# A change to a kernel

A Trainium2 kernel in Tile. Each change is traced through the code before it is run; then its result is given, and at the end why.

## The inputs

From the reference program:

~~~python
D_MODEL = 1024
BATCH = 1
SEQ = 512
DEPTH = 1
SSD_EXPAND = 2
D_INNER = SSD_EXPAND * D_MODEL
SSD_HEAD_DIM = 64
SSD_HEADS = D_INNER // SSD_HEAD_DIM
SSD_GROUPS = 8
SSD_STATE = 128
SSD_CONV = 5
SSD_CHUNK = 128
CONV_DIM = D_INNER + 2 * SSD_GROUPS * SSD_STATE
ATTN_HEAD_DIM = 64
ATTN_Q_HEADS = D_MODEL // ATTN_HEAD_DIM
ATTN_KV_HEADS = 4
ATTN_WIDTH = ATTN_Q_HEADS * ATTN_HEAD_DIM
KV_WIDTH = ATTN_KV_HEADS * ATTN_HEAD_DIM
WINDOW = 128
BLOCK = 128
N_BUCKETS = 32
MAX_DISTANCE = 128
D_FF = 4 * D_MODEL
EPS = 1e-6
IN_SPLITS = (D_INNER, CONV_DIM, 2 * SSD_HEADS, ATTN_WIDTH, KV_WIDTH, KV_WIDTH, 2 * D_MODEL)
N_IN = sum(IN_SPLITS)
kernel_name = 'hybrid_ssd_swa_encoder'
_drawn_inputs = setup_inputs
def setup_inputs(seed: int = 0) -> dict:
    key = jax.random.key(seed)
    ks = jax.random.split(key, 24)
    f32 = jnp.float32
    nrm = lambda k, shape, s: jax.random.normal(k, shape, f32) * s
    gain = lambda k, shape: 1.0 + 0.05 * jax.random.normal(k, shape, f32)
    dt0 = jnp.exp(jax.random.uniform(ks[10], (DEPTH, 2, SSD_HEADS), f32, math.log(1e-3), math.log(1e-1)))
    return {
        'x': jax.random.normal(ks[0], (BATCH, SEQ, D_MODEL), f32),
        'pre_mix_norm': gain(ks[1], (DEPTH, D_MODEL)),
        'w_in': nrm(ks[2], (DEPTH, D_MODEL, N_IN), D_MODEL ** -0.5),
        'b_gate': nrm(ks[3], (DEPTH, 2 * D_MODEL), 0.1),
        'conv_w': nrm(ks[4], (DEPTH, SSD_CONV, 1, CONV_DIM), SSD_CONV ** -0.5),
        'conv_b': nrm(ks[5], (DEPTH, CONV_DIM), 0.02),
        'dt_bias': dt0 + jnp.log(-jnp.expm1(-dt0)),
        'a_log': jnp.log(jax.random.uniform(ks[6], (DEPTH, 2, SSD_HEADS), f32, 1.0, 16.0)),
        'd_skip': gain(ks[7], (DEPTH, SSD_HEADS)),
        'ssd_norm': gain(ks[8], (DEPTH, D_INNER)),
        'w_ssd_out': nrm(ks[9], (DEPTH, D_INNER, D_MODEL), D_INNER ** -0.5),
        'attn_sink': nrm(ks[11], (DEPTH, ATTN_Q_HEADS), 0.5),
        'rel_bias_table': nrm(ks[12], (N_BUCKETS, ATTN_Q_HEADS), 0.5),
        'w_attn_out': nrm(ks[13], (DEPTH, ATTN_WIDTH, D_MODEL), ATTN_WIDTH ** -0.5),
        'w_o': nrm(ks[14], (DEPTH, D_MODEL, D_MODEL), D_MODEL ** -0.5),
        'post_mix_norm': gain(ks[15], (DEPTH, D_MODEL)),
        'pre_mlp_norm': gain(ks[16], (DEPTH, D_MODEL)),
        'w_mlp_in': nrm(ks[17], (DEPTH, D_MODEL, D_FF), D_MODEL ** -0.5),
        'w_mlp_out': nrm(ks[18], (DEPTH, D_FF, D_MODEL), D_FF ** -0.5),
        'post_mlp_norm': gain(ks[19], (DEPTH, D_MODEL)),
    }
def setup_inputs(seed=0):
    import zlib
    import numpy as np
    out = dict(_drawn_inputs(seed))
    spreads = {}
    factors = {'d_skip': 3.011, 'attn_sink': 8.0, 'conv_b': 2.76}
    for name, (base, spread) in spreads.items():
        noise = np.random.default_rng([zlib.crc32(name.encode()), seed]).standard_normal(out[name].shape)
        drawn = base * np.exp(spread * noise) if base else spread * noise
        out[name] = __import__('jax').numpy.asarray(drawn.astype(out[name].dtype))
    for name, factor in factors.items():
        out[name] = (out[name] * factor).astype(out[name].dtype)
    return out
~~~

## The kernel

This version passes the check below. Parts that the changes do not touch are left out, as marked.

~~~python
import math
from collections import deque
from contextlib import ExitStack
import numpy as np
import concourse.bass as bass
import concourse.tile as tile
from concourse import mybir
F32 = mybir.dt.float32
F32R = mybir.dt.float32r
AF = mybir.ActivationFunctionType
ALU = mybir.AluOpType
AX = mybir.AxisListType
PSUM = bass.MemoryType.PSUM
DRAM = bass.MemoryType.DRAM
S, D = 512, 1024
NT = 4
EPS = 1e-6
NEG = -1.0e30
C_Z, C_X, C_B, C_C, C_DT = 0, 2048, 4096, 5120, 6144
C_Q, C_K, C_V, C_GS, C_GA = 6208, 7232, 7488, 7744, 8768
CHUNKS = (1, 0, 2, 3)
ORDER = "xxBCzz"
SLOTS, RAW, SPL, PP, AHEAD, SPARE = 73, 3, 3, 3, 4, 6
LO_MIX = "vp"
LO_DOWN = "p", "p", "p", "vp"
WARM = 6
JOIN = (0, 2, 4, 6)
DEFER, DEFER_BY = (3, 5), 9
WARM2 = 0
EARLY = 30000
NORM2 = 1, 0, 1
LO_V = "pvpvpvpv"
SCAN = dict(load=3, weigh=(-2, -0.5), states=(0, 1), prep=(0, 1.5, 3, 4.5), outs=(2.5, 5.5), rms=9, finish=12,
            x_flip=2, b_flip=2)
LAST = dict(SCAN, prep=(0, 1, 3, 4), outs=(2.5, 5.5), rms=8, finish=10)
HEADS = dict(scores=0, flip=2, values=3.5)
FETCH, STAGE = 2, 1
BUCKET_STARTS = (1, 2, 3, 4, 5, 6, 7, 8, 12, 16, 23, 32, 46, 64, 91)
def host_constants():
    i = np.arange(128)
    cst = np.zeros((128, 512), np.float32)
    cst[:, 0:128] = i[:, None] == i[None, :]
    cst[:, 128:256] = i[:, None] <= i[None, :]
    cst[:, 256:384] = i[:, None] >= i[None, :]
    cst[:, 384:512] = 1.0
    rel = np.arange(512) - 255
# ... lines 47 to 52 left out
class Slots:
    def __init__(self, pool, n, tags):
        self.pool, self.free, self.slot, self.n, self.tags = pool, deque(range(n)), {}, 0, tags
    def get(self, name, shape=(128, 512), dtype=F32):
        s = self.free.popleft()
        self.n += 1
        t = self.pool.tile(list(shape), dtype, tag=f"s{s}", name=f"{name}_{self.n}", bufs=1)
        self.tags[t.tensor.name] = f"s{s}", 1
        self.slot[id(t)] = (s, t)
        return t
    def put(self, *tiles):
        for t in tiles:
            self.free.append(self.slot.pop(id(t))[0])
class Planner:
    HOLD = 4000
    OVERLAP = {"ACT": 95, "DVE": 78, "POOL": 37, "PE": 0, "SP": 0}
    AFTER = {"ACT": 35, "DVE": 34, "POOL": 80, "PE": 53, "SP": 60}
    def __init__(self, instructions, tags, held=()):
# ... lines 71 to 74 left out
        self.depend()
        last = None
        for n, i in enumerate(self.ins):
            if self.eng[n] == "PE":
                last = n
# ... lines 80 to 82 left out
        self.cost = [self.duration(n) for n in range(len(self.ins))]
        self.kind = [self.matmul_kind(n) if e == "PE" else None for n, e in enumerate(self.eng)]
    def matmul_kind(self, n):
        i = self.ins[n]
        outs, ins = self.operands(i.outs), self.operands(i.ins)
        return ins[0].dtype == F32R, i.tile_size[1] == 64 and outs[0].ap[0][1] == 64
    @staticmethod
    def change(a, b):
        t = 0 if a is None or a[1] == b[1] else 190 if b[1] else 147
        return t + (87 if a is not None and b[0] and not a[0] else 0)
    def next_matmul(self, some, ready, t, kind):
        now = sorted(n for n in some if ready[n] <= t)
        first = now[0]
        if kind is None or self.kind[first] == kind:
            return first
        same = [n for n in now if self.kind[n] == kind]
        if not kind[0]:
            other = [n for n in now if not self.kind[n][0]]
            return (same or other or now)[0]
        held = lambda n: ready[n] + (0 if t < EARLY else 2 if self.ins[n].is_transpose else 1) * self.HOLD
        return same[0] if same and min(held(n) for n in now if self.kind[n] != kind) > t else first
    @staticmethod
    def operands(aps):
        return [b for a in aps if (b := getattr(a, "bass_ap", None)) is not None]
    @staticmethod
    def region(ap):
# ... lines 109 to 223 left out
    COLD, LEAD, TAIL = 5600, 1000, 1300
    def transfer(self, n):
        dst, src = self.operands(self.ins[n].outs)[0], self.operands(self.ins[n].ins)[0]
        size = 4 * math.prod(d[1] for d in dst.ap)
        rows = {"rrow": 70, "csT": 120, "csE": 100, "in_w_in": 270, "in_w_mlp_in": 270, "in_w_ssd_out": 270, "in_w_attn_out": 270}
        return size / rows.get(src.tensor.name.rsplit("_", 1)[0].rstrip("01234567") if src.tensor.name.startswith(("cs", "rrow")) else src.tensor.name, 100 if size < 2 ** 17 else 310)
# ... lines 230 to 242 left out
        for _ in self.ins:
# ... lines 244 to 294 left out
class Quantum:
    def __init__(self, chunks, run, release=None):
        self.chunks, self.run = chunks, run
        self.release = len(chunks) if release is None else release
class Trunk:
    def __init__(self, ctx, tc, ins, out, dbg=None):
# ... lines 301 to 304 left out
        pool = lambda name, **kw: ctx.enter_context(tc.tile_pool(name=name, bufs=1, **kw))
# ... lines 306 to 316 left out
    def name(self, s):
        self.n += 1
        return f"{s}_{self.n}"
    def show(self, key, ap):
        if key in self.dbg:
            self.nc.sync.dma_start(self.dbg[key], ap)
    def bank(self, tag, shape=(128, 512)):
        bufs = {"pp": PP, "ps": 8 - PP}[tag]
        t = self.pm.tile([128, 512], F32, tag=tag, name=self.name(tag), bufs=bufs)
        self.tags[t.tensor.name] = tag, bufs
        return t
    def const(self, name, shape, dtype=F32):
        return self.cp.tile(list(shape), dtype, tag=name, name=name)
    def tmp(self, tag, shape, bufs=2, dtype=F32):
        t = self.cp.tile(list(shape), dtype, tag=tag, name=self.name(tag), bufs=bufs)
        self.tags[t.tensor.name] = tag, bufs
        return t
    def bcast_row(self, dst, dram, n, off=0):
        src = bass.AP(tensor=dram.tensor, offset=dram.offset + off, ap=[[0, 128], [1, n]])
        self.nc.sync.dma_start(dst, src)
    def rsqrt_mean(self, out, ssq, n, eps=EPS):
        nc = self.nc
        if ssq.shape[-1] > out.shape[-1]:
            nc.gpsimd.tensor_tensor(out, ssq[:, 0:1], ssq[:, 1:2], op=ALU.add)
            ssq = out
        nc.gpsimd.tensor_scalar(out, ssq, 1.0 / n, eps, op0=ALU.mult, op1=ALU.add)
        w = out.shape[-1]
        nc.gpsimd.tensor_tensor(out, out, self.mhalf[:, 0:1].to_broadcast([128, w]), op=ALU.pow)
    def mm(self, out, lhsT, rhs, start, stop, more=False):
        self.nc.tensor.matmul(out, lhsT, rhs, start=start, stop=stop, skip_group_check=more)
    def tr(self, out, src):
        n = src.shape[0]
        self.nc.tensor.transpose(out, src, self.ident[:n, :n])
    def mm3(self, ps, a, b, first, last, more=False):
        self.mm(ps, a[0], b[0], first, False, more)
        self.mm(ps, a[0], b[1], False, False, more)
        self.mm(ps, a[1], b[0], False, last, more)
    def split(self, hi, lo, src, scale=None):
        nc = self.nc
        if scale is None:
            nc.scalar.copy(hi, src)
            nc.vector.tensor_tensor(lo, src, hi.bitcast(F32), op=ALU.subtract)
        else:
            nc.scalar.activation(hi, src, AF.Copy, scale=scale)
            nc.vector.scalar_tensor_tensor(lo, src, scale, hi.bitcast(F32), op0=ALU.mult, op1=ALU.subtract)
    def split_by(self, hi, lo, src, g):
        self.nc.scalar.activation(hi, src, AF.Copy, scale=g)
        self.nc.vector.scalar_tensor_tensor(lo, src, g, hi.bitcast(F32), op0=ALU.mult, op1=ALU.subtract)
    def at(self, q, fn):
        self.acts.setdefault(max(q, self.now), []).append(fn)
    def later(self, d, fn):
        self.at(self.now + 1 + d, fn)
    def add(self, *quanta):
        self.quanta.extend(quanta)
    def weight_parts(self):
        hi = self.wp.tile([128, 1024], F32R, tag="wh", name=self.name("wh"), bufs=SPL)
        self.tags[hi.tensor.name] = "wh", SPL
        lo = self.wp.tile([128, 1024], F32R, tag="wl", name=self.name("wl"), bufs=SPL)
        self.tags[lo.tensor.name] = "wl", SPL
        return hi, lo
    def chunk_raw(self, i):
        if len(self.chunks[i]) == 2:
            self.chunks[i][0]()
            return
        src, kk, n, _ = self.chunks[i]
        raw = self.wp.tile([128, 1024], F32, tag="wr", name=self.name("wr"), bufs=RAW)
        self.tags[raw.tensor.name] = "wr", RAW
        self.raw[i] = raw[:, :kk * n]
        self.nc.sync.dma_start(raw[:, :kk * n].rearrange("p (k n) -> p k n", k=kk), src)
    def chunk_split(self, i):
# ... lines 387 to 389 left out
        _, kk, n, eng = self.chunks[i]
        raw = self.raw.pop(i)
        m = kk * n
        hi = self.wp.tile([128, 1024], F32R, tag="wh", name=self.name("wh"), bufs=SPL)
# ... lines 394 to 401 left out
        lo = self.wp.tile([128, 1024], F32R, tag="wl", name=self.name("wl"), bufs=SPL)
# ... lines 403 to 425 left out
    def chain(self):
        plan = Planner(self.nc.cur_bb.bb.instructions, self.tags, self.late)
        info = mybir.DependencyInfo(mybir.DependencyClass.NoSync, mybir.DependencyReason.DATA)
        for order in plan.plan().values():
            for a, b in zip(order, order[1:]):
                self.tc.add_manual_dep(plan.ins[b], plan.ins[a].name, info, reason="planned order")
    def emit(self, q):
        while q in self.acts:
            for fn in self.acts.pop(q):
                fn()
# ... lines 436 to 454 left out
        def run(parts):
            ps = self.bank("pp")
            a = act()
            for k in range(nk):
                wh, wl = parts[k // 8]
                self.mm3(ps, (wh[:, k % 8], wl[:, k % 8]), a[k], k == 0, k == nk - 1)
                if k == nk // 2 - 1:
                    self.emit(self.now + 0.5)
            done(ps)
        return Quantum(chunks, run)
    def start(self):
        nc = self.nc
        get, put = self.slots.get, self.slots.put
# ... lines 468 to 481 left out
        for _ in range(WARM):
            self.mm(dummy[:, :128], self.zero, self.zero, True, True)
        self.x0, self.wv = {}, []
        def load_x(t):
            self.x0[t] = [get("x") for _ in range(2)]
            for j in range(2):
                nc.sync.dma_start(self.x0[t][j], self.d_x[0, t * 128:(t + 1) * 128, j * 512:(j + 1) * 512])
        def load_v(k0, k1):
            w = self.wp.tile([128, 1024], F32, tag="wr", name=self.name("wr"), bufs=RAW)
            self.tags[w.tensor.name] = "wr", RAW
            w = w[:, :(k1 - k0) * 320].rearrange("p (k n) -> p k n", n=320)
            for a, b, c in ((0, 256, C_V), (256, 320, C_DT)):
                nc.sync.dma_start(w[:, :, a:b], self.d_w_in[k0 * 128:k1 * 128, c:c + b - a].rearrange("(k p) n -> p k n", p=128))
            for k in range(k0, k1):
                hi, lo = (get("wv", (128, 320), F32R) for _ in range(2))
                nc.scalar.copy(hi, w[:, k - k0])
                (nc.vector if LO_V[k] == "v" else nc.gpsimd).tensor_tensor(lo, w[:, k - k0], hi.bitcast(F32), op=ALU.subtract)
                self.wv.append((hi, lo))
# ... lines 500 to 508 left out
        for _ in range(WARM2):
# ... lines 510 to 520 left out
    def norm_x(self, t):
        nc = self.nc
        get, put = self.slots.get, self.slots.put
# ... lines 524 to 531 left out
        for j in range(2):
            nc.vector.scalar_tensor_tensor(junk[j], x[j], r, self.gb[j], op0=ALU.mult, op1=ALU.mult)
            ps = self.bank("ps")
            for k in range(4):
                self.tr(ps[:, k * 128:(k + 1) * 128], junk[j][:, k * 128:(k + 1) * 128])
# ... lines 537 to 541 left out
    def later_constants(self):
        cst = self.const("cst", [128, 384])
        self.U, self.L, self.ones = (cst[:, i * 128:(i + 1) * 128] for i in range(3))
        self.UL = cst[:, :256].rearrange("p (d s) -> p d s", d=2)
        self.nc.sync.dma_start(cst, self.d_cst[:, 128:])
    def transpose_split(self, src, name, tag="ps"):
        ps = self.bank(tag)
        for t in range(NT):
            self.tr(ps[:, t * 128:(t + 1) * 128], src(t))
        hi, lo = self.slots.get(name, dtype=F32R), self.slots.get(name, dtype=F32R)
        self.split(hi, lo, ps)
        return hi, lo
    def scan_constants(self):
        nc = self.nc
        dsk = self.slots.get("dsk", (128, 32))
        self.bcast_row(dsk, self.d_d_skip, 32)
        self.dcol = self.const("dcol", [128, 16])
        for i in range(2):
            a = slice(i * 64, (i + 1) * 64)
            nc.vector.tensor_copy(self.dcol[a], dsk[a].rearrange("p (b u) -> p b u", u=2)[:, :, i])
        self.slots.put(dsk)
        self.ones_r = self.const("ones_r", [128, 128], F32R)
        nc.scalar.copy(self.ones_r, self.ones)
    def norm_rows(self, name):
        g = [self.slots.get(name) for _ in range(2)]
        for j in range(2):
            self.bcast_row(g[j], self.__dict__["d_" + name], 512, j * 512)
        return g
    def vectors(self):
        nc = self.nc
        get, put = self.slots.get, self.slots.put
# ... lines 573 to 580 left out
        self.cv = self.const("cv", [128, 232])
        ps = self.bank("ps")
        self.tr(ps[:, 0:112], v1[:112, :])
        self.tr(ps[:, 112:232], v2[:120, :])
        nc.scalar.activation(self.cv[:, :224], ps[:, :224], AF.Copy, scale=0.5)
        nc.scalar.copy(self.cv[:, 224:], ps[:, 224:232])
        put(v1, v2)
        self.wtap = lambda t, b: self.cv[:, t * 32 + b:t * 32 + b + 1]
# ... lines 589 to 592 left out
    def bias_rows(self):
        nc = self.nc
        get, put = self.slots.get, self.slots.put
        tab, hot = get("tab", (128, 16)), get("hot")
        nc.vector.memset(tab[32:33], NEG)
        nc.sync.dma_start(tab[:32], self.d_rel_bias_table)
        nc.sync.dma_start(hot[:33], self.d_hot)
        ps = self.bank("ps")
        self.mm(ps[:16, :], tab[:33], hot[:33], True, True)
        rows = get("rows")
        nc.vector.tensor_copy(rows[:16], ps[:16, :])
        self.brow = self.dp.tile([16, 512], F32, name="brow")
# ... lines 605 to 608 left out
    def v_quantum(self, some, after):
        nc = self.nc
        def run(_):
            ps = [self.bank("ps" if t else "pp") for t in some]
            for lowest in (False, True):
                for t, p in zip(some, ps):
                    tok = slice(t * 128, (t + 1) * 128)
                    for a, b in ((0, 1),) if lowest else ((0, 0), (1, 0)):
                        if (t, a, b) == ((some[0], 1, 0) if len(some) == 1 else NORM2):
                            for u in after:
                                self.norm_x(u)
                        for k in range(8):
                            self.mm(p[:, :320], self.h[k][a][:, tok], self.wv[k][b], a + b + k == 0, b == 1 and k == 7)
            for t, p in zip(some, ps):
                if t % 2 == 0:
                    self.V.append(self.slots.get("V", (128, 2, 256)))
                nc.scalar.copy(self.V[t // 2][:, t % 2], p[:, :256])
                nc.vector.tensor_tensor(self.dtv[:, t], p[:, 256:320], self.dt_bias[:, 0], op=ALU.add)
            if t == 3:
                for a in self.wv:
                    self.slots.put(*a)
                self.dt_math()
        return Quantum([], run)
    def dt_math(self):
        nc = self.nc
        get, put = self.slots.get, self.slots.put
        bias = self.dt_bias
        self.tables = [get("tables", (128, 2, 4, 64)) for _ in range(3)]
        self.ncs = self.tables[2][:, 0]
        self.dt, self.cs, self.dec, self.coef = (self.tables[i // 2][:, i % 2] for i in range(4))
        v = self.dtv
        e, r, s2, p, al = [get("dtw", (128, 4, 64)) for _ in range(5)]
        w = v, e, r, s2, p, al
        nc.scalar.activation(e, v, AF.Abs)
        nc.scalar.activation(e, e, AF.Exp, scale=-1.0)
        nc.vector.tensor_scalar(r, e, 2.0, None, op0=ALU.add)
        nc.vector.reciprocal(r, r)
        nc.vector.tensor_tensor(e, e, r, op=ALU.mult)
        nc.vector.tensor_tensor(s2, e, e, op=ALU.mult)
        nc.vector.tensor_scalar(p, s2, 1.0 / 19, None, op0=ALU.mult)
        for n in (17, 15, 13, 11, 9, 7, 5, 3):
            nc.vector.scalar_tensor_tensor(p, p, 1.0 / n, s2, op0=ALU.add, op1=ALU.mult)
        nc.vector.scalar_tensor_tensor(p, p, 1.0, e, op0=ALU.add, op1=ALU.mult)
        nc.vector.tensor_scalar(v, v, 0.0, None, op0=ALU.max)
        nc.vector.scalar_tensor_tensor(self.dt, p, 2.0, v, op0=ALU.mult, op1=ALU.add)
        nc.scalar.activation(bias[:, 1], bias[:, 1], AF.Exp)
        nc.vector.scalar_tensor_tensor(al, self.dt, -1.0, bias[:, 1].unsqueeze(1).to_broadcast([128, 4, 64]),
                                       op0=ALU.mult, op1=ALU.mult)
        def sums():
            pc = self.bank("ps")
            pc3 = pc[:, :256].rearrange("p (c h) -> p c h", c=4)
            self.mm(pc3[:, :, 0:32], self.U, al[:, :, 0:32], True, True)
            self.mm(pc3[:, :, 32:64], self.L, al[:, :, 32:64], True, True)
            pt = self.bank("ps")
            self.mm(pt[:, :256], self.ones, al, True, True)
            nc.vector.tensor_copy(self.cs, pc3)
            nc.vector.tensor_scalar(self.ncs, self.cs, -1.0, None, op0=ALU.mult)
            pt3 = pt[:, :256].rearrange("p (c h) -> p c h", c=4)
            nc.scalar.activation(self.dec, pt3, AF.Exp)
            nc.vector.tensor_tensor(self.coef, pt3, self.cs, op=ALU.subtract)
            nc.scalar.activation(self.coef, self.coef, AF.Exp)
            nc.vector.tensor_tensor(self.coef, self.coef, self.dt, op=ALU.mult)
            put(*w)
        def rows():
            px = self.bank("ps")
            for a in range(2):
                self.tr(px[:, a * 128:(a + 1) * 128], self.cs[:, 2 * a:2 * a + 2].rearrange("p c h -> p (c h)"))
            csr, cse = get("csr", (128, 256)), get("cse", (128, 256))
            nc.vector.tensor_copy(csr, px[:, :256])
            nc.scalar.activation(cse, px[:, :256], AF.Exp)
            self.csT = self.dp.tile([64, 512], F32, name="csT")
            self.csE = self.dp.tile([64, 512], F32, name="csE")
            for dst, src in ((self.csT, csr), (self.csE, cse)):
                for c in range(2):
                    nc.sync.dma_start(dst.rearrange("h (a c t) -> c h a t", a=2, c=2)[c],
                                      src[c * 64:(c + 1) * 64].rearrange("h (a t) -> h a t", a=2))
            put(csr, cse)
            self.show("dt", self.dt)
            self.show("cs", self.cs)
        self.later(5, sums)
        self.later(6, rows)
    def kv_quanta(self):
        nc = self.nc
        get = self.slots.get
        self.KH, self.KL, self.V = [], [], []
        def k_done(ps):
            for j in range(2):
                a = slice(j * 64, j * 64 + 64)
                b = slice(64 - j * 64, 128 - j * 64)
                KH, KL = get("KH", dtype=F32R), get("KL", dtype=F32R)
                nc.scalar.copy(KH[a], ps[a])
                nc.vector.tensor_tensor(KL[a], ps[a], KH[a].bitcast(F32), op=ALU.subtract)
                nc.scalar.copy(KH[b], ps[a])
                nc.scalar.copy(KL[b], KL[a].bitcast(F32))
                self.KH.append(KH)
                self.KL.append(KL)
        hh = lambda: self.h
        return [self.cm(self.d_w_in, C_K + 128 * i, hh, k_done) for i in range(2)]
    def backward(self, ap):
        return ap.rearrange("p (n t) -> p n t", t=128)[:, :, ::-1]
    def q_quantum(self, i):
        nc = self.nc
        blocks = lambda ap: ap.rearrange("p (n t) -> p n t", t=128)
        def done(ps):
            for u in range(2):
                a = slice(u * 64, u * 64 + 64)
                b = slice(64 - u * 64, 128 - u * 64)
                q = self.slots.get("Q", dtype=F32R)
                self.Q[2 * i + u] = q
                back = self.backward(ps[a])
                nc.scalar.activation(blocks(q[a]), back, AF.Copy, scale=0.125)
                nc.vector.scalar_tensor_tensor(blocks(q[b]), back, 0.125, blocks(q[a]).bitcast(F32), op0=ALU.mult, op1=ALU.subtract)
        return self.cm(self.d_w_in, C_Q + 128 * i, lambda: self.h, done)
    def attn_bias(self, h):
        bt = self.bt[h] = self.slots.get("bt", (128, 384))
        base = self.brow[h:h + 1]
        self.nc.sync.dma_start(bt, bass.AP(tensor=base.tensor, offset=base.offset, ap=[[1, 128], [1, 384]]))
    def attn_scores(self, h):
# ... lines 727 to 730 left out
        P = []
        for n in range(4):
            j0, j1 = (128 if n == 0 else 0), (256 if n == 3 else 384)
            k0, w = n * 128 - 128 + j0, j1 - j0
            ps = self.bank("ps")
            tok = slice(n * 128, (n + 1) * 128)
            self.mm(ps[:, :w], q[:, tok], self.KH[j][:, k0:k0 + w], True, False)
            self.mm(ps[:, :w], q[:, tok], self.KL[j][:, k0:k0 + w], False, True)
            p = self.slots.get("P", (128, 384))
            nc.vector.tensor_tensor_reduce(p[:, :w], ps[:, :w], bt[:, j0:j1], 1.0, self.sink[:, h:h + 1],
                                           ALU.add, ALU.max, mx[:, n:n + 1])
            P.append((p, w))
        self.slots.put(q, bt)
        if h % 4 == 3:
            self.slots.put(self.KH[j], self.KL[j])
        nc.vector.tensor_scalar(mx, mx, -1.0, None, op0=ALU.mult)
        for n in range(4):
            p, w = P[n]
            nc.scalar.activation(p[:, :w], p[:, :w], AF.Exp, bias=mx[:, n:n + 1], accum_out=sm[:, n:n + 1])
        nc.scalar.activation(es, mx, AF.Exp, bias=self.sink[:, h:h + 1])
        nc.vector.tensor_tensor(sm, sm, es, op=ALU.add)
        nc.vector.reciprocal(sm, sm)
        for n in range(4):
            p, w = P[n]
            nc.vector.tensor_scalar(p[:, :w], p[:, :w], sm[:, n:n + 1], None, op0=ALU.mult)
        self.P[h] = P
    def attn_flip(self, h):
        self.T[h] = []
        for n, (p, w) in enumerate(self.P.pop(h)):
            pt = self.bank("ps")
            for b in range(w // 128):
                self.tr(pt[:, b * 128:(b + 1) * 128], p[:, b * 128:(b + 1) * 128])
            self.slots.put(p)
            pT = self.slots.get("pT", (128, 384))
            (self.nc.vector.tensor_copy if n % 2 else self.nc.scalar.copy)(pT[:, :w], pt[:, :w])
            self.T[h].append((pT, w))
    def attn_values(self, k):
        T = [self.T.pop(2 * k + u) for u in range(2)]
        j = k // 2
        po = self.bank("ps")
        for n in range(4):
            nb = T[0][n][1] // 128
            for b in range(nb):
                blk = max(n - 1, 0) + b
                v = self.V[blk // 2][:, blk % 2, j * 64:(j + 1) * 64]
                for u in range(2):
                    self.mm(po[u * 64:(u + 1) * 64, n * 128:(n + 1) * 128], v, T[u][n][0][:, b * 128:(b + 1) * 128],
                            b == 0, b == nb - 1)
        for pT, _ in T[0] + T[1]:
            self.slots.put(pT)
# ... lines 781 to 786 left out
    def gate_quantum(self, m, dst):
        def done(ps):
            t = dst[m] = self.slots.get("gate")
            self.nc.scalar.activation(t, ps, AF.Tanh, bias=self.gbias(m), scale=0.5)
            if m >= 8:
                self.spill(m)
        return self.cm(self.d_w_in, C_GS + m * 128, lambda: self.h, done)
    def spill(self, m):
        t = self.gate.pop(m)
        self.nc.sync.dma_start(self.gd[(m - 8) * 128:(m - 7) * 128], t)
        self.slots.put(t)
    def fetch(self, m):
        t = self.gate[m] = self.slots.get("gate")
        self.nc.sync.dma_start(t, self.gd[(m - 8) * 128:(m - 7) * 128])
    def attn_out_quantum(self, m):
        def done(ps):
            t = self.gate[8 + m]
            self.nc.vector.scalar_tensor_tensor(t, t, 1.0, ps, op0=ALU.add, op1=ALU.mult)
            self.spill(8 + m)
            if m == 7:
                for hi, lo in self.at_:
                    self.slots.put(hi, lo)
        return self.cm(self.d_w_attn_out[0], m * 128, lambda: self.at_, done)
    def conv(self, u, ps, b):
        nc = self.nc
        nc.scalar.activation(u, ps, AF.Identity, scale=self.wtap(2, b), bias=self.cbias(b))
        for t in (0, 1, 3, 4):
            d = t - 2
            a, e = max(0, -d), S - max(0, d)
            nc.vector.scalar_tensor_tensor(u[:, a:e], ps[:, a + d:e + d], self.wtap(t, b), u[:, a:e],
                                           op0=ALU.mult, op1=ALU.add)
    def silu2(self, out, half, scale=1.0):
        th = self.slots.get("th")
        self.nc.scalar.activation(th, half, AF.Tanh, scale=scale)
        self.nc.vector.scalar_tensor_tensor(out, th, 1.0, half, op0=ALU.add, op1=ALU.mult)
        self.slots.put(th)
    def ssd_quanta(self, g):
        nc = self.nc
        get, put = self.slots.get, self.slots.put
# ... lines 826 to 842 left out
        def x_done(i):
            def done(ps):
                u = get("u")
                self.conv(u, ps, 2 * g + i)
                self.silu2(u, u)
                st["u"].append(u)
                if i == 1:
                    self.later(SCAN["x_flip"], x_flip)
            return done
        def b_flip():
            pt = self.bank("ps")
            for t in range(4):
                self.tr(pt[:, t * 128:(t + 1) * 128], st["B"][:, t * 128:(t + 1) * 128])
            st["bt"] = get("bt", dtype=F32R), get("bt", dtype=F32R)
            self.split(*st["bt"], pt)
        def bc_done(key, blk):
            def done(ps):
                u = get(key)
                self.conv(u, ps, blk)
                self.silu2(u, u)
                st[key] = u
                if key == "B":
                    self.later(SCAN["b_flip"], b_flip)
            return done
        def z_done(i):
            def done(ps):
                if i == 0:
                    st["z"] = [get("z", (128, 2, 2, 128)) for _ in range(2)]
                th = get("th")
                nc.scalar.activation(th, ps, AF.Tanh, scale=0.5)
                for j in range(2):
                    half = lambda ap: ap[:, j * 256:(j + 1) * 256].rearrange("p (c t) -> p c t", c=2)
                    nc.vector.scalar_tensor_tensor(st["z"][j][:, :, i], half(th), 1.0, half(ps), op0=ALU.add, op1=ALU.mult)
                put(th)
            return done
# ... lines 878 to 885 left out
    def ssd_steps(self, g):
        nc = self.nc
        get, put = self.slots.get, self.slots.put
        st = self.grp[g]
        hd = slice(4 * g, 4 * g + 4)
        v4 = lambda ap: ap.rearrange("p (h c) -> p h c", h=4)
        dirs = {0: (0,), 1: (0, 1), 2: (0, 1), 3: (1,)}
        cols = lambda ds: slice(ds[0] * 256, ds[-1] * 256 + 256)
        by_dir = lambda t, c: t[:, c, :].rearrange("p (d h) -> p d h", d=2)[:, :, hd]
        xs = lambda c: st["x"][c // 2][:, (c % 2) * 256:(c % 2 + 1) * 256]
        ch, ps = [{} for _ in range(4)], {}
        def weigh(cs):
            st.setdefault("xd", {})
            for c in cs:
                xd = get("xd")
                for d in dirs[c]:
                    nc.gpsimd.tensor_tensor(v4(xd[:, d * 256:(d + 1) * 256]), v4(xs(c)),
                                            by_dir(self.coef, c)[:, d].unsqueeze(2).to_broadcast([128, 4, 64]), op=ALU.mult)
                hi, lo = st["xd"][c] = get("xh", dtype=F32R), get("xl", dtype=F32R)
                sl = cols(dirs[c])
                nc.scalar.copy(hi[:, sl], xd[:, sl])
                nc.vector.tensor_tensor(lo[:, sl], xd[:, sl], hi[:, sl].bitcast(F32), op=ALU.subtract)
                put(xd)
        def state(c):
            xd, p = st["xd"].pop(c), self.bank("ps")
            sl, tok = cols(dirs[c]), slice(c * 128, (c + 1) * 128)
            self.mm3(p[:, sl], [b[:, tok] for b in st["bt"]], [x[:, sl] for x in xd], True, True)
            put(*xd)
            return p
        def states0():
            st["pv"] = [get("pv") for _ in range(3)]
            p = state(0)
            nc.scalar.copy(st["pv"][0][:, 0:256], p[:, 0:256])
            p = state(3)
            nc.scalar.copy(st["pv"][1][:, 256:512], p[:, 256:512])
        def states1():
            a, b, e = st["pv"]
            lo, hi = slice(0, 256), slice(256, 512)
            def carry(d, src, src_chunk, dst, part):
                sl = (lo, hi)[d]
                dec = by_dir(self.dec, src_chunk)[:, d].unsqueeze(2).to_broadcast([128, 4, 64])
                nc.gpsimd.tensor_tensor(v4(dst[:, sl]), v4(src[:, sl]), dec, op=ALU.mult)
                nc.vector.tensor_tensor(dst[:, sl], part[:, sl], dst[:, sl], op=ALU.add)
            p1, p2 = state(1), state(2)
            carry(0, a, 1, b, p1)
            carry(1, b, 2, a, p2)
            carry(0, b, 2, e, p2)
            carry(1, a, 1, e, p1)
            st["enter"] = [e, a, b, e]
        def load(c):
            def run():
                ch[c]["r"] = get("rf"), get("rb")
                for d, r in enumerate(ch[c]["r"]):
                    base = self.csT[32 * d + 4 * g:32 * d + 4 * g + 4, c * 128:(c + 1) * 128]
                    nc.sync.dma_start(v4(r), bass.AP(tensor=base.tensor, offset=base.offset, ap=[[0, 128], [512, 4], [1, 128]]))
                ch[c]["E"] = get("E", (128, 2, 2, 128))
                for d in dirs[3 - c]:
                    base = self.csE[32 * d + 4 * g:32 * d + 4 * g + 4, c * 128:(c + 1) * 128]
                    for i in range(2):
                        src = bass.AP(tensor=base.tensor, offset=base.offset + i * 512, ap=[[0, 64], [1024, 2], [1, 128]])
                        nc.sync.dma_start(ch[c]["E"][i * 64:(i + 1) * 64, d], src)
            return run
        def similar(j):
            pc, both = self.bank("ps"), get("cb", (128, 2, 2, 128))
            st["cb"] = both
            for u in range(2):
                tok = slice((2 * j + u) * 128, (2 * j + u + 1) * 128)
                self.mm(pc[:, u * 128:(u + 1) * 128], st["B"][:, tok], st["C"][:, tok], True, True)
            products = pc[:, :256].rearrange("p (u t) -> p u t", u=2).unsqueeze(2)
            nc.vector.tensor_tensor(both, products.to_broadcast([128, 2, 2, 128]),
                                    self.UL.unsqueeze(1).to_broadcast([128, 2, 2, 128]), op=ALU.mult)
        def prep(c):
            def run():
                rf, rb = ch[c]["r"]
                cb = st["cb"][:, c % 2]
                cs, ncs, dt = by_dir(self.cs, c), by_dir(self.ncs, c), by_dir(self.dt, c)
                m, n = get("m"), get("n")
                nc.gpsimd.tensor_tensor(v4(rb), v4(rb), cs[:, 1].unsqueeze(2).to_broadcast([128, 4, 128]), op=ALU.subtract)
                for h in range(4):
                    nc.scalar.activation(v4(rf)[:, h], v4(rf)[:, h], AF.Identity, bias=ncs[:, 0, h:h + 1])
                nc.vector.tensor_tensor(rf, rf, rb, op=ALU.min)
                nc.scalar.activation(rf, rf, AF.Exp)
                for h in range(4):
                    nc.scalar.activation(v4(n)[:, h], cb[:, 0], AF.Copy, scale=dt[:, 0, h:h + 1])
                    nc.scalar.activation(v4(m)[:, h], cb[:, 1], AF.Copy, scale=dt[:, 1, h:h + 1])
                nc.vector.tensor_tensor(m, m, n, op=ALU.add)
                nc.vector.tensor_tensor(m, m, rf, op=ALU.mult)
                put(rf, rb, n)
                if c in (0, 3):
                    put(st["cb"])
                ch[c]["m"] = m
            return run
        def cross(j):
            def run():
                cs = (1, 0) if j == 0 else (2, 3)
                yos = {}
                for c in cs:
                    yo = yos[c] = self.bank("ps").rearrange("p (d i t) -> p d i t", d=2, i=2)
                    for d in dirs[3 - c]:
                        for i in range(2):
                            S = st["enter"][c][:, d * 256 + i * 128:d * 256 + (i + 1) * 128]
                            self.mm(yo[:, d, i], S, st["C"][:, c * 128:(c + 1) * 128], True, True)
                for c in cs:
                    dd = slice(dirs[3 - c][0], dirs[3 - c][-1] + 1)
                    E = ch[c]["E"]
                    nc.vector.tensor_tensor(E[:, dd], yos[c][:, dd], E[:, dd], op=ALU.mult)
            return run
        def within(j):
            def run():
                cs = (1, 0) if j == 0 else (2, 3)
                w = st["w"][j]
                yd = self.bank("ps").rearrange("p (c i t) -> p c i t", c=2, i=2)
                for c in cs:
                    x, m = xs(c), ch[c]["m"]
                    for i in range(2):
                        for u in range(2):
                            h = 2 * i + u
                            self.mm(yd[u * 64:(u + 1) * 64, c % 2, i], x[:, h * 64:(h + 1) * 64], v4(m)[:, h], True, True)
                    put(m)
                nc.vector.tensor_tensor(w, yd, w, op=ALU.add)
            return run
        def total(j):
            def run():
                cs = (1, 0) if j == 0 else (2, 3)
                w = st["w"][j]
                for c in cs:
                    wc, E = w[:, c % 2], ch[c]["E"]
                    for d in dirs[3 - c]:
                        nc.gpsimd.tensor_tensor(wc, wc, E[:, d], op=ALU.add)
                    put(E)
            return run
        def gated(j):
            def run():
                cs = (1, 0) if j == 0 else (2, 3)
                w = st["w"][j]
                for c in cs:
                    wc = w[:, c % 2]
                    nc.gpsimd.tensor_tensor(wc, wc, st["z"][j][:, c % 2], op=ALU.mult)
                if "ssq" not in st:
                    st["ssq"] = get("ssq")
                sq = get("sq", (128, 2, 2, 128))
                nc.scalar.activation(sq, w, AF.Square)
                half = st["ssq"][:, j * 256:(j + 1) * 256].rearrange("p (c t) -> p c t", c=2)
                nc.gpsimd.tensor_tensor(half, sq[:, :, 0], sq[:, :, 1], op=ALU.add)
                put(sq)
                if j == 1:
                    put(*st["x"], *st["z"])
                    hi, lo = st["sq"] = get("sh", dtype=F32R), get("sl", dtype=F32R)
                    self.split(hi, lo, st["ssq"])
                    put(st["ssq"])
            return run
        def outs(j):
            def run():
                cross(j)()
                total(j)()
                if j == 1:
                    put(st["B"], st["C"], *st["bt"], *st["pv"])
                    if g not in DEFER:
                        inner()
            return run
        def inner():
            within(0)()
            within(1)()
            gated(0)()
            gated(1)()
        def rms():
            ps = self.bank("ps")
            for n, part in enumerate(st["sq"]):
                self.mm(ps, self.ones_r, part, n == 0, n == 1)
            r = st["rstd"] = get("rstd")
            nc.scalar.copy(r[:1], ps[:1])
            col = self.tmp("rcol", [128, 4], 2)
            row = self.dp.tile([2, 512], F32, name=f"rrow{g}")
# ... lines 1059 to 1079 left out
    def place_head(self, h, q):
        at = lambda d: round(2 * (q + d)) / 2
        self.at(at(-2), lambda: self.attn_bias(h))
        self.at(at(HEADS["scores"]), lambda: self.attn_scores(h))
        self.at(at(HEADS["flip"]), lambda: self.attn_flip(h))
        if h % 2:
            k = h // 2
            self.joined.append(k)
            if k not in JOIN:
                some, self.joined = self.joined, []
                self.at(at(HEADS["values"]), lambda: [self.attn_values(i) for i in some])
# ... lines 1091 to 1113 left out
    def split_y(self, k0, k1):
        nc = self.nc
        if k0 == 0:
            self.wy = self.wide()[1]
            self.slots.put(*self.tables)
        for k in range(k0, k1):
            hi, lo = self.wy[k - 6] if 6 <= k < 14 else self.twin("y")
            nc.scalar.copy(hi, self.yT[k])
            nc.vector.tensor_tensor(lo, self.yT[k], hi.bitcast(F32), op=ALU.subtract)
            self.slots.put(self.yT[k])
            self.ys.append((hi, lo))
    def ssd_out_done(self, ps, m):
        nc = self.nc
        t = self.gate[m]
        nc.vector.scalar_tensor_tensor(t, t, 1.0, ps, op0=ALU.add, op1=ALU.mult)
        nc.vector.tensor_tensor(t, t, self.gate[8 + m], op=ALU.add)
        self.slots.put(self.gate.pop(8 + m))
        self.mix_first(m, t)
        if m >= 4:
            self.mix_second(m - 4)
        if m == 7:
            for a in self.ys[:6] + self.ys[14:]:
                self.slots.put(*a)
    def wide(self):
        t = []
        for i in range(4):
            a = self.sp.tile([128, 4, 512], F32R, tag=f"b{i}", name=self.name("b"), bufs=1)
            self.tags[a.tensor.name] = f"b{i}", 1
            t.append(a)
        return t, [(t[k // 4][:, k % 4], t[2 + k // 4][:, k % 4]) for k in range(8)]
    def twin(self, name):
        return self.slots.get(name + "h", dtype=F32R), self.slots.get(name + "l", dtype=F32R)
    @staticmethod
    def halves(p):
        return tuple(x[:, :256] for x in p), tuple(x[:, 256:] for x in p)
    def mix_first(self, m, g):
        k, i = m % 4, m // 4
        if i == 0:
            p = self.twin("fa")
            self.mheld.append({"A12": p})
            self.mf[k]["A11"], self.mf[k]["A12"] = self.halves(p)
        self.split(*self.mf[k][("A11", "A12")[i]], g[:, :256])
# ... lines 1156 to 1175 left out
        def part(k0, k1, c, n):
            return w[k0 * 128:k1 * 128, c:c + n].rearrange("(k p) n -> p k n", p=128), k1 - k0, n, "p"
        def most(parts):
            ps = self.bank("pp")
            banks.append(ps)
            for k in range(14):
                wh, wl = parts[k // 8]
                self.mm3(ps, (wh[:, k % 8], wl[:, k % 8]), self.ys[k], k == 0, False)
        def rest(parts):
            wh, wl = parts[0]
            for m, ps in enumerate(banks):
                c = slice(m * 128, (m + 1) * 128)
                for k in (14, 15):
                    self.mm3(ps, (wh[:, k - 14, c], wl[:, k - 14, c]), self.ys[k], False, k == 15)
                self.ssd_out_done(ps, m)
# ... lines 1191 to 1193 left out
    def reload_x1(self):
        for t in range(NT):
            for j in range(2):
                x1 = self.x1[t][j] = self.slots.get("x1")
                self.nc.sync.dma_start(x1, self.x1d[t * 128:(t + 1) * 128, j * 512:(j + 1) * 512])
    def load_x(self):
        self.x1d = self.dp.tile([512, 1024], F32, name="x1d")
        self.x1 = [[self.slots.get("x1") for _ in range(2)] for _ in range(NT)]
        for t in range(NT):
            for j in range(2):
                self.nc.sync.dma_start(self.x1[t][j], self.d_x[0, t * 128:(t + 1) * 128, j * 512:(j + 1) * 512])
        self.g2 = self.norm_rows("post_mix_norm")
        self.x2 = {}
        for t in range(NT):
            self.x2[t] = [self.slots.get("x2") for _ in range(2)]
            for a, b in zip(self.x2[t], self.x1[t]):
                self.nc.scalar.activation(a, b, AF.Copy, scale=self.rst0[:, t:t + 1])
    def held_back(self, fn):
        n = len(self.nc.cur_bb.bb.instructions)
        fn()
        self.late |= {i.name for i in self.nc.cur_bb.bb.instructions[n:]}
# ... lines 1215 to 1235 left out
        def src(i, j, k):
            r0 = (4 * i + k) * 128
            return self.d_w_o[0, r0:r0 + 128, j * 512:(j + 1) * 512]
        def done(t, j, ps, _):
            if (t, j) not in acc:
                acc[t, j] = self.slots.get("h2")
                self.nc.scalar.copy(acc[t, j], ps)
            else:
                left[t, j] -= 1
                self.nc.vector.tensor_tensor(acc[t, j], acc[t, j], ps, op=ALU.add)
            if all((t, i) in acc and left[t, i] == 0 for i in range(2)):
                self.mix_done(t, [acc[t, i] for i in range(2)])
# ... lines 1248 to 1312 left out
        get, put = self.slots.get, self.slots.put
# ... lines 1314 to 1337 left out
    def block(i):
        part, n = divmod(i, 8)
        return 8 * part + n // 2 + 4 * (n % 2)
    def up_quantum(self, i):
        return self.cm(self.d_w_mlp_in[0], self.block(i) * 128, lambda: self.h2, lambda ps: self.up_done(ps, i))
    def up_halves(self, n):
# ... lines 1344 to 1347 left out
        def product(m, t2):
            wh, wl = held[m]
            tok = slice(t2 * 256, (t2 + 1) * 256)
            for k in range(8):
                hi, lo = self.h2[k]
                self.mm3(banks[m][:, tok], (wh[:, k], wl[:, k]), (hi[:, tok], lo[:, tok]), k == 0, k == 7)
        def first(parts):
            held.extend(parts)
            for m in range(n):
                banks.append(self.bank("pp" if m < 2 else "ps"))
                product(m, 0)
        def second(m):
            def run(_):
                product(m, 1)
                self.up_done(banks[m], m)
            return run
        return [Quantum(chunks, first, 0)] + [Quantum([], second(m), 1) for m in range(n)]
    def fold(self, steps, src, ops, held, done, lo, tags, staged=None):
        nc = self.nc
        get, put = self.slots.get, self.slots.put
# ... lines 1368 to 1377 left out
        add = lambda c, a, b: nc.vector.tensor_tensor(c, a, b, op=ALU.add)
# ... lines 1379 to 1391 left out
        def chunk(n, c):
            ks = 2 * c, 2 * c + 1
            def loads():
                for x in need[n]:
                    for k in ks:
                        raw[x, k] = get("wd")
                        nc.sync.dma_start(raw[x, k], staged[x][k * 128:(k + 1) * 128] if x[0] == "T" else
                                          src(int(x[1]) - 1, int(x[2]) - 1, k))
# ... lines 1400 to 1414 left out
            return loads, make
        def product(a, b, bank, after, last):
            def run(parts):
                first = bank not in banks
                if first:
                    banks[bank] = [self.bank(tags[bank]) for _ in range(2)]
                for u in range(2):
                    tok = slice(u * 128, (u + 1) * 128)
                    for c in [slice(0, 512)] if not last or u == 0 else [slice(0, 256), slice(256, 512)]:
                        for k in range(4):
                            hi, low = ops[k][a]
                            wh, wl = parts[k // 2][0][k % 2]
                            self.mm3(banks[bank][u][:, c], (hi[:, tok], low[:, tok]), (wh[:, c], wl[:, c]),
                                     first and k == 0, k == 3, not first)
                        for t, j in after:
                            done(2 * t + u, j, banks[bank][u], c)
                for f in held + [{a: part[1]} for part in parts]:
                    put(*f.pop(a, ()))
# ... lines 1433 to 1438 left out
        def src(i, j, k):
            r0 = (8 * part + 4 * i + k) * 128
            return self.d_w_mlp_out[0, r0:r0 + 128, j * 512:(j + 1) * 512]
        left = {(t, j): 1 if t > 1 and j == 0 else 2 for t in range(4) for j in range(2)}
        def done(t, j, ps, c):
            if (t, j) not in self.acc:
                self.acc[t, j] = self.slots.get("acc")
                self.nc.scalar.copy(self.acc[t, j], ps)
            else:
                self.nc.vector.tensor_tensor(self.acc[t, j][:, c], self.acc[t, j][:, c], ps[:, c], op=ALU.add)
            left[t, j] -= c.stop == 512
            if part == 3 and (left[t, j] == 0 or left[t, j] == 1 and c.stop == 256):
                self.down_done(t, j, c)
# ... lines 1452 to 1485 left out
    def build(self):
# ... lines 1487 to 1493 left out
        self.gd = self.dp.tile([1024, 512], F32, name="gd")
# ... lines 1495 to 1522 left out
        self.wot = {f"T{i}": self.dp.tile([512, 512], F32, name=f"wot{i}") for i in range(1, 5)}
# ... lines 1524 to 1544 left out
        self.run_quanta()
def hybrid_encoder_kernel(ctx, tc, ins, out, dbg=None):
    Trunk(ctx, tc, ins, out, dbg).build()
_INS = ["x", "pre_mix_norm", "w_in", "b_gate", "conv_w", "conv_b", "dt_bias", "a_log", "d_skip", "ssd_norm",
        "w_ssd_out", "attn_sink", "rel_bias_table", "w_attn_out", "w_o", "post_mix_norm", "pre_mlp_norm",
        "w_mlp_in", "w_mlp_out", "post_mlp_norm"]
def kernel(**inputs):
# ... lines 1552 to 1557 left out
    for name, a in list(given.items()) + [("cst", cst), ("hot", hot)]:
        arrays[f"in_{name}"] = a
        args[name] = nc.dram_tensor(f"in_{name}", a.shape, mybir.dt.from_np(a.dtype), kind="ExternalInput").ap()
    out = nc.dram_tensor("out_0", (1, S, D), F32, kind="ExternalOutput").ap()
# ... lines 1562 to 1566 left out
~~~

## The check

Each version is built for the chip and then run in the instruction-level simulator with its race detector on. The run must end, and the outputs must be finite and agree with the reference within bounds. A version can fail by a data race, a semaphore race, a deadlock, NaN or inf, wrong values, a read of memory that it has not written, or a refusal by the build. The simulator fills memory that was never written with NaN and refuses most reads of bytes that still belong to an earlier tile. Tile gives a tile its slot at its first write; tiles of one tag take their slots in the order in which the code first writes them, while other ready work may be reordered; a deadlock over slots is found when the kernel is built.

## Change 1, to the kernel above

~~~diff
--- before.py
+++ after.py
@@ -16,6 +16,7 @@
 NT = 4
 EPS = 1e-6
 NEG = -1.0e30
+BIG = 3.0e38
 C_Z, C_X, C_B, C_C, C_DT = 0, 2048, 4096, 5120, 6144
 C_Q, C_K, C_V, C_GS, C_GA = 6208, 7232, 7488, 7744, 8768
 CHUNKS = (1, 0, 2, 3)
@@ -633,9 +634,10 @@
         nc = self.nc
         get, put = self.slots.get, self.slots.put
         bias = self.dt_bias
-        self.tables = [get("tables", (128, 2, 4, 64)) for _ in range(3)]
-        self.ncs = self.tables[2][:, 0]
-        self.dt, self.cs, self.dec, self.coef = (self.tables[i // 2][:, i % 2] for i in range(4))
+        self.tables = [get("tables", (128, 2, 4, 64)) for _ in range(2)]
+        self.dec, self.coef, self.nb = (self.tables[i // 2][:, i % 2] for i in range(3))
+        dtc = get("dtc", (128, 2, 4, 64))
+        self.dt, self.cs = (dtc[:, i] for i in range(2))
         v = self.dtv
         e, r, s2, p, al = [get("dtw", (128, 4, 64)) for _ in range(5)]
         w = v, e, r, s2, p, al
@@ -662,7 +664,9 @@
             pt = self.bank("ps")
             self.mm(pt[:, :256], self.ones, al, True, True)
             nc.vector.tensor_copy(self.cs, pc3)
-            nc.vector.tensor_scalar(self.ncs, self.cs, -1.0, None, op0=ALU.mult)
+            nc.vector.tensor_scalar(e, self.dt, 1e-36, None, op0=ALU.max)
+            nc.scalar.activation(e, e, AF.Ln)
+            nc.vector.tensor_tensor(self.nb, e, self.cs, op=ALU.subtract)
             pt3 = pt[:, :256].rearrange("p (c h) -> p c h", c=4)
             nc.scalar.activation(self.dec, pt3, AF.Exp)
             nc.vector.tensor_tensor(self.coef, pt3, self.cs, op=ALU.subtract)
@@ -682,9 +686,7 @@
                 for c in range(2):
                     nc.sync.dma_start(dst.rearrange("h (a c t) -> c h a t", a=2, c=2)[c],
                                       src[c * 64:(c + 1) * 64].rearrange("h (a t) -> h a t", a=2))
-            put(csr, cse)
-            self.show("dt", self.dt)
-            self.show("cs", self.cs)
+            put(csr, cse, dtc)
         self.later(5, sums)
         self.later(6, rows)
     def kv_quanta(self):
@@ -958,19 +960,15 @@
             def run():
                 rf, rb = ch[c]["r"]
                 cb = st["cb"][:, c % 2]
-                cs, ncs, dt = by_dir(self.cs, c), by_dir(self.ncs, c), by_dir(self.dt, c)
-                m, n = get("m"), get("n")
-                nc.gpsimd.tensor_tensor(v4(rb), v4(rb), cs[:, 1].unsqueeze(2).to_broadcast([128, 4, 128]), op=ALU.subtract)
-                for h in range(4):
-                    nc.scalar.activation(v4(rf)[:, h], v4(rf)[:, h], AF.Identity, bias=ncs[:, 0, h:h + 1])
-                nc.vector.tensor_tensor(rf, rf, rb, op=ALU.min)
-                nc.scalar.activation(rf, rf, AF.Exp)
-                for h in range(4):
-                    nc.scalar.activation(v4(n)[:, h], cb[:, 0], AF.Copy, scale=dt[:, 0, h:h + 1])
-                    nc.scalar.activation(v4(m)[:, h], cb[:, 1], AF.Copy, scale=dt[:, 1, h:h + 1])
-                nc.vector.tensor_tensor(m, m, n, op=ALU.add)
-                nc.vector.tensor_tensor(m, m, rf, op=ALU.mult)
-                put(rf, rb, n)
+                nb = by_dir(self.nb, c)
+                for d, r in enumerate((rf, rb)):
+                    for h in range(4):
+                        nc.scalar.activation(v4(r)[:, h], v4(r)[:, h], AF.Exp, bias=nb[:, d, h:h + 1])
+                    nc.vector.scalar_tensor_tensor(v4(r), v4(r), BIG, cb[:, d].unsqueeze(1).to_broadcast([128, 4, 128]),
+                                                   op0=ALU.min, op1=ALU.mult)
+                m = rf
+                nc.vector.tensor_tensor(m, rf, rb, op=ALU.add)
+                put(rb)
                 if c in (0, 3):
                     put(st["cb"])
                 ch[c]["m"] = m
~~~

### Trace

1. The diff, hunk by hunk.
 - Module constant: `BIG = 3.0e38` is new.
 - `dt_math` head: `self.tables` falls from three slots to two, named `dec`, `coef` and `nb`. A slot `dtc` of shape (128, 2, 4, 64) holds `dt` and `cs`. `ncs` is gone.
 - `sums`: the negation of `cs` becomes a floor of `dt` into `e`, an `AF.Ln` in place, and a subtraction into `self.nb`.
 - `rows`: `dtc` is put with `csr` and `cse`; two `show` calls go.
 - `prep`: slots `m` and `n`, the Pool subtraction, the `min` of the two exponents and the single Exp go. Eight Exp activations with bias `nb`, two `scalar_tensor_tensor` and one add replace them. `rf` becomes `m`, and only `rb` is put.

2. Views. For i = 0, 1, 2, `self.tables[i // 2][:, i % 2]` gives tables[0][:, 0], tables[0][:, 1] and tables[1][:, 0]. Each is [128, 4, 64]. Plane tables[1][:, 1] has no name, so no printed line reads it unwritten. `self.dt, self.cs = (dtc[:, i] for i in range(2))` gives two disjoint planes. A slot is (128, 512) fp32, and 2·4·64 = 512, so each fits.

3. Who writes before who reads? `self.dt` is written by the last softplus line of `dt_math`. `self.cs` is written by `nc.vector.tensor_copy(self.cs, pc3)` in `sums`. `e` is element 1 of `w`, and its last old read is `scalar_tensor_tensor(p, p, 1.0, e, ...)`, ahead of `sums`. The floor line therefore overwrites dead data, and `put(*w)` comes after `self.nb` has read `e`. `coef` still reads `self.dt` and `self.cs` before `dtc` is released.

4. Is `dtc` released too early? `self.later(5, sums)` and `self.later(6, rows)` put `rows` one quantum after `sums`. `rows` traces the transposes of `self.cs` before `put(csr, cse, dtc)`. Later printed readers of `self.dt`, `self.cs` or `self.ncs` were only in `prep` and in the two `show` calls, and those lines are removed. `weigh` reads `coef` and `carry` reads `dec`, both in `self.tables`, which `split_y` puts. The left-out parts of `ssd_quanta`, `rms` and `finish` are not shown and are not guessed at. A later owner of the slot waits through Tile's release of the earlier tile.

5. Slot balance. `dt_math` takes 2 + 1 + 5 slots where it took 3 + 5, so the start is equal; after `rows` there is one fewer held. In `prep`, `get("m")` and `get("n")` disappear. The old code put `rf`, `rb`, `n` and left `m`; the new code puts `rb` and leaves `rf` as `m`. `within` does `put(m)` with `m = ch[c]["m"]`, the tile object `rf` itself, so `self.slot[id(t)]` is found exactly once. No slot is lost or released twice. Slot numbers shift through the FIFO deque, yet every put still follows the last traced use. The left-out `plan` orders the engines; no printed line makes a cycle.

6. Shapes and legality in `prep`. `by_dir(self.nb, c)` gives [128, 2, 4], and `nb[:, d, h:h + 1]` is a [128, 1] bias. `cb` is [128, 2, 128], so `cb[:, d].unsqueeze(1).to_broadcast([128, 4, 128])` matches `v4(r)`. All operands lie in SBUF from partition 0, so the VectorE inputs share a start quadrant. `min` then `mult` with an fp32 immediate of 3.0e38 is below fp32's largest value. In `sums`, VectorE works SBUF to SBUF and Ln runs on ScalarE, a listed function.

7. Does the algebra agree? Column t of row s in `rf` is cs_f(t). The new factor is exp(cs_f(t) + ln dt(s) − cs_f(s)) = dt·exp(cs_f(t) − cs_f(s)), multiplied by the product masked with U (s ≤ t). `rb` is the mirror with L. Old code summed both masked products times dt, then multiplied by exp of the smaller exponent. For s < t only the forward mask is one and the forward exponent is the smaller; for s > t the reverse; on the diagonal both exponents are 0 and both terms are added. The two forms agree at every place the mask keeps. Chunks 1, 0, 2, 3 use the same index rule, so the first, a middle and the last trip behave alike.

8. Values where the mask is zero. `al` is −dt·exp(a_log), so `cs` falls along the forward direction. For t < s the exponent is cs_f(t) − cs_f(s) = Σ dt·A over t+1..s, which is positive. Formerly `nc.vector.tensor_tensor(rf, rf, rb, op=ALU.min)` ran before the Exp, so every Exp argument was at most zero up to rounding. That bound has been removed with the block; the new clamp runs after Exp.

9. How large can the argument be? `a_log` gives A between 1 and 16, and `dt_bias` is the inverse softplus of up to 0.1. `w_in` is scaled by D^−0.5, so the projection added to the bias has spread near 1. For a head with dt0 near 0.1, mean dt is about 0.1·1.6 = 0.16. With A = 8 over 127 steps the sum is about 163; with A = 16, about 325. Adding ln dt of about −2 leaves far more than 88.7, where fp32 exp overflows. With 64 head-directions, a dt0 log-uniform on [0.001, 0.1] and A uniform on [1, 16], several draws pass that mark. So `nc.scalar.activation(v4(r)[:, h], v4(r)[:, h], AF.Exp, bias=nb[:, d, h:h + 1])` writes +inf into `rf` and `rb`, on every schedule.

10. Is the inf harmless to the numbers? The next VectorE line computes min(inf, 3.0e38) = 3.0e38, then 3.0e38 × 0 = 0. At kept places the factor is at most about dt, so the clamp does nothing. The final arithmetic is finite and correct, and no NaN follows. What remains is the infinite intermediate in SBUF, read by that VectorE line. The list of failures names NaN or inf as a way to fail; the Trainium skill does not say how a simulator treats such a value.

11. Remaining places. Ln receives at least 1e-36, about −82.9, so no −inf arises; real dt stays near 1e-5 or more. The Trainium skill's ScalarE page places exp and ln together in one table set, and states that a load is placed ahead of an activation that needs one, so the new Ln is not left with a missing table. The exponent's rounding is close to the old one, as `cs` of a few hundred is differenced either way. Ordering among the ScalarE writes, the VectorE multiply and the TensorE read in `within` follows from Tile's dependencies on the tiles.

12. Weighing. Slots, views, shapes and algebra all close. The one certain event on any schedule is overflow of the forward and backward Exp in their masked triangles, met in the first `prep`. Its effect on the output is erased by `op0=ALU.min`, so a pass remains quite possible if only outputs are tested for finiteness. Since inf on the way counts as a failure and the bound before Exp is gone, the forecast is a failure by a non-finite intermediate.

Verdict before the run: it produces NaN or inf (chance of passing: 42 in 100).

### Result

The version produced NaN or inf.

~~~text
NonfiniteError: dt.float32@rf_107_1079_set+256:[[512, 128], [1, 128]]_acted has 854 nonfinite elements, 5.21240234375%
~~~

## Trying a fix

Steps 8 to 10 found this: the 854 nonfinite elements (5.21%) are one 128-by-128 head block of `rf`, starting at column 256, hence `h` = 2, after its unbounded Exp. A repair must bound the exponent before Exp; `cs` fits the unused table plane.

~~~diff
--- before.py
+++ after.py
@@ -636,7 +636,7 @@
         bias = self.dt_bias
         self.tables = [get("tables", (128, 2, 4, 64)) for _ in range(2)]
-        self.dec, self.coef, self.nb = (self.tables[i // 2][:, i % 2] for i in range(3))
+        self.dec, self.coef, self.nb, self.cs = (self.tables[i // 2][:, i % 2] for i in range(4))
         dtc = get("dtc", (128, 2, 4, 64))
-        self.dt, self.cs = (dtc[:, i] for i in range(2))
+        self.dt = dtc[:, 0]
         v = self.dtv
         e, r, s2, p, al = [get("dtw", (128, 4, 64)) for _ in range(5)]
@@ -961,6 +961,7 @@
                 rf, rb = ch[c]["r"]
                 cb = st["cb"][:, c % 2]
-                nb = by_dir(self.nb, c)
+                nb, cs = by_dir(self.nb, c), by_dir(self.cs, c)
                 for d, r in enumerate((rf, rb)):
+                    nc.vector.tensor_tensor(v4(r), v4(r), cs[:, d].unsqueeze(2).to_broadcast([128, 4, 128]), op=ALU.min)
                     for h in range(4):
                         nc.scalar.activation(v4(r)[:, h], v4(r)[:, h], AF.Exp, bias=nb[:, d, h:h + 1])
~~~

With `r` at most `cs` of its partition, adding `nb` leaves at most ln dt up to rounding, so Exp cannot overflow. Kept places already satisfy the bound, apart from rounding. Slot counts stay the same, and `cs` now lives until `split_y`. The new VectorE instructions alter the planned order, and values computed through Ln have not yet met the output comparison; both risks look small. Chance of passing: 86 in 100.

The patched version passed the check.

The pass bears out the forecast: with the `min` ahead of the Exp, no nonfinite intermediate is left, and the values computed through Ln agree within the bounds; the patched version was not run on a chip. The patch cures the fault, at two more VectorE instructions per `prep`. `BIG` and the second plane of `dtc` are now idle. The 854 elements lie in the head block of 16384; they are not the whole block.

## Why change 1 failed

The rule comes from the check, which here counted a nonfinite value in an intermediate as a failure. Before the change, `nc.vector.tensor_tensor(rf, rf, rb, op=ALU.min)` kept the kept side's non-positive exponent ahead of the single Exp. By the code's arithmetic, min(inf, 3.0e38)·0 is 0, so on a chip the outputs would likely be unharmed; this was not run there.

The trace in hindsight. The forecast was right. Step 6's "VectorE works SBUF to SBUF" holds for the new lines of `sums` but not for all its lines, since `nc.vector.tensor_copy(self.cs, pc3)` reads PSUM. Step 8 decided the case by noting that the `min` before the Exp had gone, and step 9 put numbers to it. The result settles the doubt in step 10: an infinite intermediate fails even though `BIG` would have erased it. The message shows `rf` only, so inf in `rb`, and that the first `prep` meets it, stay unshown. The mean of dt in step 9 was an estimate from the input scales. Step 4 left the unseen parts of `ssd_quanta`, `rms` and `finish` open; the patched version keeps `put(csr, cse, dtc)` with `self.dt` in `dtc`, so the early release of `dt` passed in the simulator. It keeps `cs` in the tables until `split_y`, so its pass says nothing of an early release of `cs`.

To carry over. When a change moves a bound or mask from before an Exp to after it, work out the largest argument at the places that the mask discards: a check that tests intermediates fails on inf there, even if a later clamp and a zero erase it.
